# A change to a kernel

A Trainium2 kernel in raw Bass. Each change is traced through the code before it is run; then its result is given, and at the end why.

## The inputs

From the reference program:

~~~python
D_MODEL = 1024
BATCH = 1
SEQ = 256
DEPTH = 2
CHUNK = 64
D_FF = 4096
LN_EPS = 1e-5
NORM_EPS = 1e-6
H_A = 4
DK_A = 128
DV_A = 128
CONV_K = 4
A_QK = H_A * DK_A
A_V = H_A * DV_A
H_B = 4
D_B = 128
B_PREV = 8
REL_CLIP = 128
B_W = H_B * D_B
H_C = 8
HKV_C = 2
G_C = H_C // HKV_C
D_C = 64
WINDOW = 128
C_PREV = WINDOW // CHUNK
C_Q = H_C * D_C
C_KV = HKV_C * D_C
N_BRANCH = 3
IN_SPLITS = (A_QK, A_QK, A_V, H_A, H_A, A_V, B_W, B_W, B_W, C_Q, C_KV, C_KV)
D_IN = sum(IN_SPLITS)
N_EVEN = (DEPTH + 1) // 2
N_ODD = DEPTH // 2
EPS = 1e-6
ROPE_THETA = 10000.0
D_FF_2 = -(-(8 * D_MODEL) // (3 * 256)) * 256
CONV_WIDTH = D_MODEL // 2
POOL_WIDTH = D_MODEL - CONV_WIDTH
POOL_WINDOWS = (2, 4, 8, 16)
POOL_GROUP = POOL_WIDTH // len(POOL_WINDOWS)
SHORT_CONV_K = 3
EVEN_IN = 3 * CONV_WIDTH + POOL_WIDTH
HEAD_DIM = 64
NSA_WIDTH = D_MODEL // 2
NSA_HEADS = NSA_WIDTH // HEAD_DIM
NSA_KV_GROUPS = 2
GROUP_SIZE = NSA_HEADS // NSA_KV_GROUPS
KV_WIDTH = NSA_KV_GROUPS * HEAD_DIM
def setup_inputs(seed=0):
    out = dict(first_inputs(seed))
    for name, value in second_inputs(seed + 1).items():
        if name != "x":
            out[name + "_2"] = value
    return out
def setup_inputs(seed=0):
    import zlib
    import numpy as np
    out = dict(_drawn_inputs(seed))
    spreads = {}
    factors = {'b_in': 8.0,
     'a_log': 3.249,
     'gdn_norm_g': 8.0,
     'rel_bias': 8.0,
     'sinks': 8.0,
     'b_gate': 8.0,
     'q_norm_2': 8.0,
     'k_norm_2': 8.0,
     'cmp_pos_2': 6.027,
     'conf_dw_b_2': 7.311,
     'conf_ln_g_2': 4.925,
     'conf_ln_b_2': 8.0}
    for name, (base, spread) in spreads.items():
        noise = np.random.default_rng([zlib.crc32(name.encode()), seed]).standard_normal(out[name].shape)
        drawn = base * np.exp(spread * noise) if base else spread * noise
        out[name] = jnp.asarray(drawn.astype(out[name].dtype))
    for name, factor in factors.items():
        out[name] = (out[name] * factor).astype(out[name].dtype)
    return out
~~~

## The kernel

This version passes the check below. Parts that the changes do not touch are left out, as marked.

~~~python
# ... lines 1 to 4 stand in the diff
ALU = mybir.AluOpType
ACT = mybir.ActivationFunctionType
AX = mybir.AxisListType.X
F = mybir.dt.float32
R = mybir.dt.float32r
P = 128
T = 256
D = 1024
K = 1024
# ... lines 14 to 31 left out
C_CNT = C_SIN + 2 * 32
# ... lines 33 to 36 left out
def shape_constants():
    i = np.arange(P)[:, None]
    j = np.arange(P)[None, :]
    same = i // 64 == j // 64
# ... lines 41 to 57 left out
    before = np.where((i >= 64) & (j < 64), -NEG, abs(P + i - j))
# ... lines 59 to 66 left out
    seen = (n[None, :] < 15) & (n[None, :] * 16 + 31 <= pos[:, None])
    inv = 1.0 / (10000.0 ** (np.arange(0, 64, 2, dtype=np.float32) / np.float32(64)))
    ang = pos[:, None].astype(np.float32) * inv[None, :].astype(np.float32)
    for at, table in ((C_CM1, seen.astype(np.float32)), (C_CMB, np.where(seen, 0.0, NEG)),
                      (C_COS, np.cos(ang)), (C_SIN, np.sin(ang))):
        for t in range(2):
            out[:, at + 32 * t:at + 32 * t + 32] = table[t * P:(t + 1) * P]
    for g, w in enumerate((2, 4, 8, 16)):
        out[:, C_CNT + 16 * g:C_CNT + 16 * g + 16] = 1.0 / np.minimum(np.arange(16) + 1, w)
# ... lines 76 to 81 stand in the diff
    return slice(t * P, t * P + P)
def bcast(ap, *shape):
    return ap.to_broadcast(list(shape))
def over(ap, n):
    return ap.unsqueeze(2).to_broadcast([ap.shape[0], ap.shape[1], n])
def heads(ap, n):
    return ap.unsqueeze(1).to_broadcast([ap.shape[0], n, ap.shape[1]])
def flat(v):
    return v.rearrange("(r p) -> r p", p=P)
# ... lines 91 to 93 left out
    def up(self, *events, by=1):
        self.count += by
        for event in events:
            self.value[event] = self.count
        return self.handle, by
# ... lines 99 to 127 left out
        self.n, self.emptied, self.full = n, emptied, ("bank", use)
# ... lines 129 to 136 left out
        self.slots, self.after = [slot], after
        self.h, self.l = self.hi_out, self.lo_out = [self.part(v) for v in slot]
    def place_mixed(self, slot, after, mixed):
        self.slots, self.after, self.mixed = self.slots + [slot], self.after + after, mixed
# ... lines 141 to 144 left out
class Tiles:
    def __init__(self, nc, a, ctx):
# ... lines 147 to 160 left out
        self.PS = ctx.enter_context(nc.psum_tensor("PS", [P, 8, 512], F))
# ... lines 162 to 167 left out
        def at(kb, name, shape, dt=F):
# ... lines 169 to 183 left out
        self.more_slots = [tuple(at(72 + 8.125 * n + 4.0625 * m, f"W{'HL'[m]}{SPL + n}", [P, KU, UW], R) for m in range(2))
# ... lines 185 to 204 left out
    def mixer1_tiles(self, at):
# ... lines 206 to 226 left out
        self.W = {n: at(4 * i, f"g{n}", [P, 8, P]) for i, n in enumerate(("KBE", "VBT", "KDC", "UU"))}
        self.W["WT"] = at(16, "gWT", [P, 2, 8, 64])
        for i, some in enumerate((["DD", "MS0"], ["LL", "O0"], ["LT", "DS", "SSD"], ["QKD", "MS1", "O1"], ["AT"], ["BB"], ["BT"],
                                  ["PW", "BS"])):
            for n in some:
                self.W[n] = at(20 + 2 * i, f"g{n}", [P, 8, 64])
        self.WF = {n: self.W[n][:, :, :].rearrange("p h n -> p (h n)") for n in ("PW", "BB", "BT", "LT", "AT", "O0", "O1", "SSD")}
# ... lines 234 to 252 left out
    def odd_tiles(self, at):
# ... lines 254 to 282 left out
        self.MS = self.SX[:, 304:336]
    def vector_table(self):
        a = self.a
        groups = [[], [], []]
        for l in range(2):
            for key, c0, n in (("qb", 2056, 4), ("kb", 2568, 4), ("qc", 3592, 4), ("kc", 4104, 1),
                               ("qkv", 0, 12)):
                groups[0].append(((key, l), flat(a["b_in"][l, c0:c0 + n * P])))
# ... lines 291 to 338 left out
class Program:
# ... lines 340 to 342 left out
    def wait_ge(self, name, event):
        sig = self.s[name]
        value = sig.value[event] if self.counted else 0
        if self.passed.get(name, 0) < value:
            self.passed[name] = value
            self.e.wait_ge(sig.handle, value)
# ... lines 349 to 361 left out
    gd_flip = gd_flipped = gd_base = level_mask = level_first = level_mid = level_second = level_add = nothing
# ... lines 363 to 368 left out
class TensorProgram(Program):
    def emptied(self, b):
        self.wait_each(b.emptied)
# ... lines 372 to 393 left out
    def rows_part(self, u, k0, t, parts, x, first, last):
        k = self.k
        self.wait_ge("lo", u.n)
        for kk in range(u.nk):
            kt = k0 + kk
            self.wait_each(x.ready(kt, t))
            st, sp = first and kk == 0, last and kk == u.nk - 1
# ... lines 401 to 406 left out
        ended = ([u.used] if t == 1 else []) + ([bks[t].full for _, _, bks in parts] if last else [])
# ... lines 408 to 425 left out
    def seven_part(self, u, kt, hs, bks, qs, x, first, last):
# ... lines 427 to 437 left out
        if first:
            self.emptied(qs[0])
            self.emptied(qs[1])
        for b, c, (ah, al), (wh, wl), st, sp in ((qs[0], left, a11, b11, first, False), (bks[0], left, a12, b21, False, False),
                                                 (bks[0], right, s4, b22, False, False), (bks[1], left, a22, t4, False, False),
                                                 (qs[1], left, s1, t1, first, False), (qs[0], right, s2, t2, False, last),
                                                 (qs[1], right, s3, t3, False, last)):
# ... lines 445 to 448 left out
        ins.then_inc(*self.s["mm"].up(u.used, *([qs[0].full, qs[1].full] if last else [])))
# ... lines 450 to 544 left out
    def gd_rows(self, l, b):
# ... lines 546 to 548 left out
        for g in range(8):
            for r in HALVES:
                ins = self.e.matmul(k.PS[r, b.n, csl(g)], k.sc["GG"][r, g:g + 1].to_broadcast([64, 64]), k.cm["tri"][r, r],
# ... lines 552 to 560 left out
    def gd_products(self, l, j0, j1, b):
# ... lines 562 to 565 left out
        for g in range(8):
            for c, r in enumerate(HALVES):
                cols = slice(P * (g // 4) + 64 * c, P * (g // 4) + 64 * c + 64)
                ins = self.e.matmul(k.PS[r, b.n, csl(g)], k.QX[:, j0 + g % 4, cols], k.QX[:, j1 + g % 4, cols],
                                    start=True, stop=True)
        ins.then_inc(*self.s["mm"].up(b.full))
    def gd_flip(self, l, n, b):
        k = self.k
        self.wait_ge("gdn_v", (l, n))
        self.emptied(b)
        for g in range(8):
# ... lines 577 to 606 stand in the diff
        self.wait_ge("gdn_v", (l, "vbt", 1))
        for t in range(2):
            self.emptied(ub[t])
            for h in range(4):
                for r in HALVES:
                    ins = self.e.matmul(k.PS[r, ub[t].n, tsl(h)], k.W["BT"][r, 4 * t + h, :], k.W["VBT"][r, 4 * t + h, :],
                                        start=True, stop=True)
            ins.then_inc(*self.s["mm"].up(ub[t].full))
        for b in wb:
            self.emptied(b)
        for g in range(8):
            for c, r in enumerate(HALVES):
                ins = self.e.matmul(k.PS[:, wb[c].n, csl(g)], k.W["KBE"][r, g, :], k.W["BT"][r, g, :], start=True, stop=True)
        ins.then_inc(*self.s["mm"].up(wb[0].full, wb[1].full))
    def gd_state(self, l, t, c, b, ba):
        k = self.k
        r = HALVES[c]
# ... lines 624 to 626 left out
        for h in range(4):
            ins = self.e.matmul(k.PS[r, b.n, tsl(h)], k.W["WT"][:, c, 4 * t + h, :], k.SS[:, tsl(h)], start=True, stop=True)
# ... lines 629 to 634 left out
    def gd_out(self, l, t, c, bb, b):
        k = self.k
        r = HALVES[c]
        first = t == 0 and c == 0
        if first:
# ... lines 640 to 642 left out
        def new(h):
            return k.W["UU"][r, h, :] if first else k.VN[r, tsl(h)]
        if b is not None:
            self.emptied(b)
            for h in range(4):
                ins = self.e.matmul(k.PS[:, b.n, tsl(h)], k.W["KDC"][r, 4 * t + h, :], new(h), start=True, stop=True)
            ins.then_inc(*self.s["mm"].up(b.full))
        self.wait_ge("gdn_a", (l, "AT"))
        if c == 0:
            self.emptied(bb)
        for h in range(4):
            ins = self.e.matmul(k.PS[r, bb.n, tsl(h)], k.W["AT"][r, 4 * t + h, :], new(h), start=True, stop=True)
        ins.then_inc(*self.s["mm"].up((l, "out", 2 * t + c), *([bb.full] if c == 1 else [])))
# ... lines 656 to 669 left out
    def conv_taps4(self, j, p, b):
# ... lines 671 to 675 left out
        for q in range(4):
            r = slice(32 * q, 32 * q + 32)
            c0 = j % 2 * T
            ins = self.e.matmul(k.PS[r, b.n, c0:c0 + T], k.DG[p // 4][:, p % 4, q, :], k.Z4[:, 4 * j + q, p:p + T],
# ... lines 680 to 690 left out
    def cmp_hidden(self, b):
# ... lines 692 to 696 left out
        for j in range(16):
            for n, r in enumerate(HALVES):
# ... lines 699 to 720 left out
    def cmp_out(self, b):
# ... lines 722 to 725 left out
        for n in range(2):
            for g in range(2):
                for m in range(2):
                    c0 = (2 * n + g) * 64
                    ins = self.e.matmul(k.PS[:, b.n, c0:c0 + 64], k.GH[:, m, 2 * n + g].rearrange("p c n -> p (c n)"),
# ... lines 731 to 760 left out
    def odd_scores(self, I, bb):
# ... lines 762 to 765 left out
        for b in bb:
            self.emptied(b)
        for some in ([[(0, 0), (0, 1)], [(1, 0), (1, 1)]] if t else [[(0, 0)], [(0, 1)], [(1, 0)], [(1, 1)]]):
            for x, n in some:
                h = I.hs[n]
                ins = self.e.matmul(I.score(bb, x, n), k.QTT[I.rows(h), h // 2, tsl(t)],
                                    k.KTT[I.rows(h), 2 * x + h // 4, 0:nk], start=True, stop=True, skip_group_check=True)
        ins.then_inc(*self.s["mm"].up(*[b.full for b in bb]))
# ... lines 774 to 780 left out
    def odd_out(self, I, b):
# ... lines 782 to 788 left out
        for part, n in ([(part, n) for part in parts for n in range(2)] if t else
                        [(part, n) for n in range(2) for part in parts]):
            h = I.hs[n]
            if part is None:
# ... lines 793 to 796 left out
            ins = self.e.matmul(I.out(b, n), v, p, start=part == (0, 0), stop=part is None, skip_group_check=True)
# ... lines 798 to 812 left out
class ScalarProgram(Program):
# ... lines 814 to 819 left out
    def cut(self, u):
# ... lines 821 to 824 left out
        if u.seven:
            self.wait_ge("mix", (u.n, "t4"))
            self.e.activation(u.hi_out, raw, ACT.Copy).then_inc(*self.s["hi"].up((u.n, "w")))
            self.e.activation(u.h2, u.mixed.rearrange("p k n -> p (k n)"), ACT.Copy).then_inc(*self.s["hi"].up(u.n))
            return
        self.e.activation(u.hi_out, raw, ACT.Copy).then_inc(*self.s["hi"].up(u.n))
    def turn_split(self, b, hi, lo, event):
        n = hi.shape[1]
        self.wait_ge("mm", b.full)
        self.e.activation(hi, self.k.PS[:, b.n, 0:n * P].rearrange("p (k n) -> p k n", k=n),
                          ACT.Copy).then_inc(*self.s["turn_hi"].up(event))
# ... lines 836 to 842 left out
    def rms_stats(self, seq, t, rg, x_half):
        k = self.k
        o = 40 + 2 * t
        first, second = k.ST[:, o:o + 1], k.ST[:, o + 1:o + 2]
        self.wait_each(x_half[0])
        self.e.activation(k.HN[:, t, 0:512], k.X[:, t, 0:512], ACT.Square,
                          accum_out=first).then_inc(*self.s["rms_a"].up((seq, t, "sq0")))
        self.wait_ge("const_v", "eps")
        self.wait_ge("rms_a", (seq, t, "sq0"))
        self.e.activation(first, first, ACT.Identity, bias=k.eps[1e-6],
# ... lines 853 to 858 left out
        self.e.activation(second, second, ACT.Sqrt, bias=first, scale=1.0 / D).then_inc(*self.s["rms_a"].up((seq, t, "root")))
    def half_sum(self, f, seq, sl, n, part, j, b, free):
        self.wait_each(free)
        self.wait_ge("mm", b.full)
        self.e.activation(f[2 + part][:, n, j * T:j * T + T], self.k.PS[:, b.n, 0:T],
                          ACT.Copy).then_inc(*self.s["ffn_a"].up((seq, sl, n, part, j)))
# ... lines 865 to 867 left out
    def hidden_split(self, f, seq, sl, n, event):
        kt = 4 * sl + 2 * n
        self.wait_ge("ffn_v", (seq, sl, n))
        self.e.activation(f[0][:, kt:kt + 2, :], f[3][:, n, :].rearrange("p (k n) -> p k n", k=2),
                          ACT.Copy).then_inc(*self.s["turn_hi"].up(event))
    def seven_split(self, f, hs, seq, sl, n, event):
        self.wait_ge("ffn_v", (seq, sl, n, "s4"))
        w = hs[0].shape[1]
        self.e.activation(hs[0], f[2][:, n, 0:w * P].rearrange("p (k n) -> p k n", k=w), ACT.Copy).then_inc(*self.s["turn_hi"].up(event))
    def seven_ends(self, seq, half, qs, q, scale, x_ready):
        self.wait_ge("mm", qs[0].full)
        self.e.activation(q, self.k.PS[:, qs[0].n, 0:256], ACT.Copy).then_inc(*self.s["ffn_a"].up((seq, "q1", half)))
# ... lines 880 to 883 left out
    def softmax_exp(self, A):
        k = self.k
        if A.sink is not None:
# ... lines 887 to 893 left out
    def att_turned(self, A, b):
        n = len(A.blocks) * P
        self.wait_ge("mm", b.full)
        self.e.activation(A.pt[:, 0:n], self.k.PS[:, b.n, 0:n], ACT.Copy).then_inc(*self.s["att_a"].up((A.id, "pt")))
    def out_hi(self, event, b, nt, t0, t, hi, lo, rows=slice(0, P)):
        src = self.k.PS[rows, b.n, 0:nt * P].rearrange("p (k n) -> p k n", k=nt)
        self.wait_ge("mm", b.full)
        self.e.activation(hi[rows, t0:t0 + nt, tsl(t)], src, ACT.Copy).then_inc(*self.s["turn_hi"].up(event))
# ... lines 902 to 921 left out
    def conv_first(self, l, j):
        k = self.k
        self.wait_ge("proj_a", (l, "q", j))
        self.e.activation(k.QX[:, j, :], k.QP[:, j, 3:259], ACT.Copy,
# ... lines 926 to 938 left out
        self.wait_ge("gdn_v", (l, "diag", 4))
        self.wait_ge("const_v", "eps")
        self.e.activation(k.NR, k.NR, ACT.Sqrt, bias=k.eps[1e-6]).then_inc(*self.s["gdn_a"].up((l, "rs")))
    def gd_decay(self, l, b):
        k = self.k
        self.wait_ge("gdn_v", (l, "dm"))
        self.e.activation(k.W["DD"], k.W["DD"], ACT.Exp).then_inc(*self.s["gdn_a"].up((l, "dd")))
    def gd_flipped(self, l, n, to, b):
# ... lines 947 to 956 stand in the diff
            self.wait_ge("mm", ub[t].full)
            self.e.activation(k.W["UU"][:, 4 * t:4 * t + 4, :], k.PS[:, ub[t].n, :].rearrange("p (h n) -> p h n", h=4),
                              ACT.Copy).then_inc(*self.s["gdn_a"].up((l, "uu", t)))
        for c in range(2):
            self.wait_ge("mm", wb[c].full)
            self.e.activation(k.W["WT"][:, c], k.PS[:, wb[c].n, :].rearrange("p (g n) -> p g n", g=8),
                              ACT.Copy).then_inc(*self.s["gdn_a"].up((l, "wt", c)))
    def gd_sum(self, l, t, ba, bb):
        k = self.k
        self.wait_ge("gdn_v", (l, "o", t))
        for h in range(4):
            ins = self.e.activation(k.WF["PW"][:, tsl(h)], k.WF[f"O{t}"][:, tsl(h)], ACT.Square,
# ... lines 969 to 985 left out
    def mixed(self, g, b):
        k = self.k
        self.wait_ge("mm", b.full)
        self.e.activation(k.YTH[:, 4 + g, :], k.PS[:, b.n, 0:T], ACT.Copy,
                          scale=k.vec["pool_scale"][:, g:g + 1]).then_inc(*self.s["even_a"].up(("yh", 4 + g)))
    def even_values(self, t, b):
        k = self.k
        self.wait_ge("mm", b.full)
        self.e.activation(k.RV[:, t, :], k.PS[:, b.n, :], ACT.Copy).then_inc(*self.s["even_a"].up(("rv", t)))
    def channels(self, t, b):
# ... lines 996 to 998 left out
        self.e.activation(k.VP[:, :, 16 + t * P:16 + t * P + P], k.PS[:, b.n, :].rearrange("p (k n) -> p k n", k=4),
                          ACT.Copy).then_inc(*self.s["even_a"].up(("vp", t)))
    def even_part(self, part, j, b):
        k = self.k
        if part == 1:
            self.wait_ge("mm", b.full)
            self.e.activation(k.CG[:, j, :], k.PS[:, b.n, 0:T], ACT.Copy).then_inc(*self.s["even_a"].up(("cg", j)))
        if part == 0:
            self.wait_ge("even_v", ("y", j))
            self.e.activation(k.YTH[:, j, :], k.YC[:, j, :], ACT.Copy).then_inc(*self.s["even_a"].up(("yh", j)))
    def odd_kv(self, t, b):
# ... lines 1010 to 1012 left out
        self.e.activation(k.RT[t][:, 12:14, :], pv[:, 0], ACT.Copy)
        self.e.activation(k.VV[:, 2, t, :], k.PS[:, b.n, 128:256], ACT.Copy)
        self.e.activation(k.RT[t][:, 8:10, :], pv[:, 2], ACT.Copy)
        self.e.activation(k.VV[:, 0, t, :], k.PS[:, b.n, 384:512], ACT.Copy).then_inc(*self.s["odd_a"].up(("kv", t)))
    def odd_win(self, t, b):
        k = self.k
        self.wait_ge("mm", b.full)
        self.e.activation(k.RT[t][:, 10:12, :], k.PS[:, b.n, 0:128].rearrange("p (g d) -> p g d", d=64), ACT.Copy)
        self.e.activation(k.VV[:, 1, t, :], k.PS[:, b.n, 128:256], ACT.Copy)
        self.e.activation(k.SX[:, 256 + 24 * t:280 + 24 * t], k.PS[:, b.n, 256:280],
                          ACT.Sigmoid).then_inc(*self.s["odd_a"].up(("win", t), ("vv", t)))
    def rotate_norms(self, kind, h0, h1):
        k = self.k
        ms = k.MS[:, 0:24].rearrange("p (t h) -> p t h", t=2)[:, :, h0:h1]
# ... lines 1027 to 1044 left out
    def odd_q(self, t, b):
        k = self.k
        self.wait_ge("mm", b.full)
        self.e.activation(k.RT[t][:, 0:8, :], k.PS[:, b.n, :].rearrange("p (h d) -> p h d", d=64),
                          ACT.Copy).then_inc(*self.s["odd_a"].up(("rq", t)))
# ... lines 1050 to 1053 left out
    def cmp_turn(self, b):
        k = self.k
        self.wait_ge("mm", b.full)
        for m in range(2):
            self.e.activation(k.GH[:, m], k.PS[:, b.n, tsl(m)].rearrange("p (g i) -> p g i", g=4)
                              .unsqueeze(2).to_broadcast([P, 4, 4, 32]), ACT.Copy).then_inc(*self.s["odd_a"].up(("gh", m)))
    def features(self, kind, t, b):
# ... lines 1061 to 1063 left out
        self.e.activation(dst[:, :, tsl(t)], k.PS[:, b.n, :].rearrange("p (k n) -> p k n", k=4),
                          ACT.Copy).then_inc(*self.s["odd_a"].up(("qkt", kind, t)))
    def cmp_out(self, b):
# ... lines 1067 to 1069 left out
        for i in range(4):
            r = slice(32 * i, 32 * i + 32)
            self.e.activation(k.VCB[r, i], k.PS[r, b.n, 128:256].rearrange("p (g d) -> p g d", g=2),
                              ACT.Copy).then_inc(*self.s["odd_a"].up(("vcb", i)))
        kr = k.PS[:, b.n, 0:128].rearrange("p (g d) -> p g d", g=2)
        ms = k.MS[:, 24:26]
# ... lines 1076 to 1079 left out
    def cmp_keys(self, b):
        k = self.k
        self.wait_ge("mm", b.full)
        self.e.activation(k.KCT, k.PS[:, b.n, 0:256].rearrange("p (g n) -> p g n", g=2)[:, :, 0:32],
                          ACT.Copy).then_inc(*self.s["odd_a"].up("kct"))
# ... lines 1085 to 1088 left out
    def cmp_probs_turn(self, b):
        k = self.k
        self.wait_ge("mm", b.full)
        self.e.activation(k.PTC, k.PS[:, b.n, :].rearrange("p (m n) -> p m n", m=4), ACT.Copy).then_inc(*self.s["odd_a"].up("ptc"))
    def odd_turn(self, I, i, blocks, b):
        k = self.k
        c0 = i * 512
        self.wait_ge("mm", b.full)
        self.e.activation(I.pt[:, c0:c0 + 512], k.PS[:, b.n, :], ACT.Copy).then_inc(*self.s["odd_a"].up((I.id, "pt", i)))
# ... lines 1098 to 1104 left out
    def conf_back(self, t, b):
# ... lines 1106 to 1112 left out
        self.e.activation(k.OTH[:, 4:8, tsl(t)], k.ZS[:, :, tsl(t)], ACT.Copy).then_inc(*self.s["turn_hi"].up(("conf", t)))
class VectorProgram(Program):
# ... lines 1115 to 1126 left out
        up = self.s["mix"].up
# ... lines 1128 to 1146 left out
    def vectors(self, g, b):
        k = self.k
        r, c0 = k.staged[g]
        self.wait_ge("mm", b.full)
        self.e.tensor_copy(k.VEC[:, c0:c0 + r], k.PS[:, b.n, 0:r]).then_inc(*self.s["vec"].up(g))
# ... lines 1152 to 1218 left out
        up = self.s["ffn_v"].up
# ... lines 1220 to 1233 left out
    def seven_ends(self, seq, half, qs, q, scale, x_ready):
        k = self.k
        up = self.s["ffn_v"].up
        c0 = 512 * half
        q5, q6, q7 = k.PS[:, qs[1].n, 0:256], k.PS[:, qs[0].n, 256:512], k.PS[:, qs[1].n, 256:512]
        x11, x12, x21, x22 = [k.X[:, t, c:c + 256] for t in range(2) for c in (c0, c0 + 256)]
# ... lines 1240 to 1296 left out
    def z_inputs(self, l, t, b0, b1):
        k = self.k
        self.wait_ge("mm", b1.full)
        self.wait_ge("d_bias0", (l, "za"))
        self.e.tensor_tensor(k.Z[:, t, 256:512], k.PS[:, b1.n, 0:256], k.GB[:, 0, 264:520], ALU.add)
# ... lines 1302 to 1318 left out
    def softmax_max(self, A):
        if A.sink is not None:
# ... lines 1321 to 1330 left out
    def softmax_end(self, A):
        self.wait_ge("att_a", (A.id, "exp"))
        if A.sink is not None:
# ... lines 1334 to 1346 left out
        up = self.s["gdn_v"].up
# ... lines 1348 to 1360 left out
        up = self.s["gdn_v"].up
# ... lines 1362 to 1373 left out
        up = self.s["gdn_v"].up
# ... lines 1375 to 1405 left out
    def gd_diag(self, l, j0, n, b):
        k = self.k
        self.wait_ge("mm", b.full)
        self.e.tensor_tensor(k.W[n], k.PS[:, b.n, :].rearrange("p (g n) -> p g n", g=8), heads(k.half["ident"], 8),
                             ALU.mult).then_inc(*self.s["gdn_v"].up((l, "square", j0)))
        self.wait_ge("gdn_v", (l, "square", j0))
        self.e.tensor_reduce(k.NR[:, 2 * j0:2 * j0 + 8], k.W[n], AX, ALU.add).then_inc(*self.s["gdn_v"].up((l, "diag", j0)))
    def gd_factors(self, l, free):
        k = self.k
        up = self.s["gdn_v"].up
# ... lines 1416 to 1420 left out
        self.e.tensor_tensor(tok["B1"], k.sc["BE"], kn, ALU.mult).then_inc(*up((l, "b1")))
        self.e.tensor_scalar(tok["RQ"], qn, 128.0 ** -0.5, None, ALU.mult).then_inc(*up((l, "rq")))
        self.wait_ge("gdn_v", (l, "b1"))
        self.e.tensor_tensor(tok["B2"], tok["B1"], kn, ALU.mult).then_inc(*up((l, "b2")))
        self.wait_ge("gdn_v", (l, "rq"))
        self.e.tensor_tensor(tok["RQ2"], tok["RQ"], tok["RQ"], ALU.mult).then_inc(*up((l, "rq2")))
        self.wait_ge("gdn_v", (l, "b2"))
        self.wait_ge("gdn_a", (l, "ex"))
        self.e.tensor_tensor(tok["B3"], tok["B2"], k.EX[:, 0:8], ALU.mult).then_inc(*up((l, "b3")))
    def gd_decay(self, l, b):
# ... lines 1431 to 1433 left out
        self.e.scalar_tensor_tensor(out=k.W["DD"], in0=k.PS[:, b.n, :].rearrange("p (g n) -> p g n", g=8), scalar=-1.0,
# ... lines 1435 to 1437 left out
        self.e.tensor_tensor(k.W["DD"], k.W["DD"], heads(k.half["decay"], 8),
                             ALU.add).then_inc(*self.s["gdn_v"].up((l, "dm")))
    def gd_keys(self, l, t, b):
# ... lines 1441 to 1445 left out
        self.e.tensor_tensor(k.W["KBE"][:, g4, :], kv, over(k.tok["B3"][:, g4], P), ALU.mult)
        self.e.tensor_tensor(k.W["KDC"][:, g4, :], kv, over(k.EX[:, 8 + 4 * t:12 + 4 * t], P),
                             ALU.mult).then_inc(*self.s["gdn_v"].up((l, "kdc", t)))
    def gd_values(self, l, t, b):
# ... lines 1450 to 1452 left out
        self.wait_ge("gdn_v", (l, "b1"))
        self.e.tensor_tensor(k.W["VBT"][:, g4, :], k.PS[:, b.n, :].rearrange("p (h n) -> p h n", h=4),
                             over(k.tok["B1"][:, g4], P), ALU.mult).then_inc(*self.s["gdn_v"].up((l, "vbt", t)))
    def gd_lower(self, l, b1):
        k = self.k
        kk = k.PS[:, b1.n, :].rearrange("p (g n) -> p g n", g=8)
        self.wait_ge("gdn_a", (l, "dd"))
        self.wait_ge("gdn_g", (l, "bs"))
        self.e.tensor_tensor(k.W["DS"], k.W["DD"], k.W["BS"], ALU.mult).then_inc(*self.s["gdn_v"].up((l, "ds")))
        self.wait_ge("gdn_v", (l, "ds"))
        self.wait_ge("mm", b1.full)
        self.e.tensor_tensor(k.W["LL"], kk, k.W["DS"], ALU.mult).then_inc(*self.s["gdn_v"].up((l, "LL")))
    def gd_attend(self, l, b):
# ... lines 1466 to 1468 left out
        self.e.tensor_tensor(k.W["QKD"], k.PS[:, b.n, :].rearrange("p (g n) -> p g n", g=8), k.W["DD"],
                             ALU.mult).then_inc(*self.s["gdn_v"].up((l, "QKD")))
    def gd_base(self, l, n, src):
        k = self.k
        to, mask = {"bb": ("BB", "m1"), "bt": ("BT", "t1")}[n]
        self.wait_ge("gdn_v", (l, "LL"))
        if n == "bt":
            self.wait_ge("gdn_a", (l, "LT"))
        self.e.scalar_tensor_tensor(out=k.W[to], in0=k.W[src], scalar=-1.0, in1=heads(k.half[mask], 8), op0=ALU.mult,
# ... lines 1478 to 1492 stand in the diff
        self.wait_ge("mm", b.full)
        self.wait_ge("gdn_a", (l, "uu", t))
        self.e.scalar_tensor_tensor(out=k.VN[r, :].rearrange("p (h n) -> p h n", h=4),
                                    in0=k.PS[r, b.n, :].rearrange("p (h n) -> p h n", h=4), scalar=-1.0,
                                    in1=k.W["UU"][r, 4 * t:4 * t + 4, :], op0=ALU.mult,
                                    op1=ALU.add).then_inc(*self.s["gdn_v"].up((l, "vn", 2 * t + c)))
    def gd_update(self, l, t, c, b):
        k = self.k
# ... lines 1501 to 1503 left out
        else:
            self.wait_ge("mm", (l, "seen", 2 * t + c))
            self.wait_ge("gdn_g", (l, "ssd", 2 * t + c))
            ins = self.e.tensor_tensor(k.SS, k.PS[:, b.n, :], k.WF["SSD"], ALU.add)
        ins.then_inc(*self.s["gdn_v"].up((l, "state", 2 * t + c)))
    def gd_sum(self, l, t, ba, bb):
        k = self.k
        o = k.WF[f"O{t}"]
        self.wait_ge("mm", bb.full)
        r = slice(0, P) if t else HALVES[1]
        if t == 0:
            self.e.tensor_copy(o[0:64, :], k.PS[0:64, bb.n, :])
# ... lines 1516 to 1519 left out
        self.e.tensor_tensor(o[r, :], k.PS[r, bb.n, :], o[r, :], ALU.add).then_inc(*self.s["gdn_v"].up((l, "o", t)))
    def gd_norm(self, l, t):
        k = self.k
        up = self.s["gdn_v"].up
        g4 = slice(4 * t, 4 * t + 4)
        v, o = k.tok["RT"][:, g4], k.WF[f"O{t}"]
# ... lines 1526 to 1568 left out
    def pooled(self, g):
# ... lines 1570 to 1582 left out
        c0 = C_CNT + 16 * g
# ... lines 1584 to 1587 left out
        self.e.tensor_tensor(k.PL[:, g, 0:16], cur[:, 16:32], k.CO[:, c0:c0 + 16],
# ... lines 1589 to 1625 left out
    def rotate_norms(self, kind, h0, h1):
        k = self.k
        up = self.s["odd_v"].up
        ms = k.MS[:, 0:24].rearrange("p (t h) -> p t h", t=2)[:, :, h0:h1]
# ... lines 1630 to 1645 left out
        up = self.s["odd_v"].up
# ... lines 1647 to 1680 left out
    def cmp_norm(self, b):
        k = self.k
        up = self.s["odd_v"].up
        kr = k.PS[:, b.n, 0:128].rearrange("p (g d) -> p g d", g=2)
        ms, kn = k.MS[:, 24:26], k.KCN[:, :, 0, :]
# ... lines 1686 to 1698 left out
        up = self.s["odd_v"].up
# ... lines 1700 to 1713 left out
        up = self.s["odd_v"].up
# ... lines 1715 to 1735 left out
    def odd_max(self, I, bb):
        k = self.k
        self.wait_ge("d_const", "landed")
        for i, (A, b) in enumerate(zip(I.views, bb)):
# ... lines 1740 to 1770 left out
        up = self.s["odd_v"].up
# ... lines 1772 to 1785 left out
class GpsimdProgram(Program):
# ... lines 1787 to 1840 left out
    def gd_factors(self, l, free):
        k = self.k
        self.wait_ge("gdn_v", (l, "b2"))
        self.wait_each(free)
        self.e.tensor_tensor(k.W["BS"], over(k.tok["B2"], 64), heads(k.half["strict"], 8),
                             ALU.mult).then_inc(*self.s["gdn_g"].up((l, "bs")))
    def level_mask(self, l, n, sz):
# ... lines 1848 to 1850 left out
        if n:
            self.wait_ge("mm", (l, "first", n - 1))
        self.e.tensor_tensor(k.W[f"MS{n % 2}"], k.W["LT"], heads(k.half[f"t{sz}"], 8),
                             ALU.mult).then_inc(*self.s["gdn_g"].up((l, "ms", n)))
    def gd_state(self, l, t, c, b, ba):
# ... lines 1856 to 1859 left out
        self.e.tensor_tensor(k.WF["SSD"].rearrange("p (h n) -> p h n", h=4), k.SS.rearrange("p (h n) -> p h n", h=4),
# ... lines 1861 to 1959 left out
class SyncProgram(Program):
# ... lines 1961 to 1965 left out
    def load(self, u, before):
        if before is not None:
# ... lines 1968 to 1981 left out
class Item:
# ... lines 1983 to 1988 left out
        self.at = [k.SX[:, o + 2 * i:o + 2 * i + 20] for i in range(2)]
# ... lines 1990 to 1992 left out
    def score(self, bb, x, n):
        c0 = x * self.nk if self.t else (2 * x + n) * P
        return self.k.PS[:, bb[n if self.t else 0].n, c0:c0 + self.nk]
# ... lines 1996 to 1999 left out
def wsrc(w, k0, nk, c0, nc_):
    return w[k0 * P:(k0 + nk) * P, c0:c0 + nc_].rearrange("(k p) n -> p k n", p=P)
# ... lines 2002 to 2004 left out
class Walk:
# ... lines 2006 to 2011 left out
        self.more = False
# ... lines 2013 to 2018 left out
    def load(self, n):
        if self.units is None or n >= len(self.units) or n in self.loaded:
# ... lines 2021 to 2023 left out
    def cut(self, n):
        if self.units is None or n >= len(self.units) or n in self.cuts:
# ... lines 2026 to 2028 left out
        if len(some) < (2 if u.seven else 1) or u.seven and self.mix_free is None:
# ... lines 2030 to 2038 left out
        if n + 1 < len(self.units) and self.units[n + 1].seven and n + 1 in self.loaded and self.mix_free is not None:
# ... lines 2040 to 2048 left out
    def take(self, src, seven=0):
        n = self.taken
        self.taken += 1
        if self.units is None:
# ... lines 2053 to 2061 left out
    def ahead(self, count, n=None):
        n = self.taken if n is None else n
# ... lines 2064 to 2067 left out
    def free(self, u):
        if self.units is not None:
# ... lines 2070 to 2075 left out
        self.more = False
        self.slots = [s for s in self.slots if s[0] not in self.k.more_slots]
    def bank(self):
        n, emptied = self.banks.pop(0)
        self.uses += 1
        return Bank(n, self.uses, emptied)
    def drop(self, b, *events):
        self.banks.append((b.n, list(events)))
# ... lines 2084 to 2118 left out
    def rows(self, w, nk, c0, parts, x, order=None, first_n=2, last_n=2):
# ... lines 2120 to 2127 left out
        for size in sizes:
            held = [(k0, self.take(wsrc(w, k0, min(KU, nk - k0), c0, wide))) for k0 in k0s[g:g + size]]
# ... lines 2130 to 2138 left out
    def cols(self, w, c0, nt, bks, x, steps=1):
        for k0 in range(0, 8, KU):
            u = self.take(wsrc(w, k0, KU, c0, nt * P))
# ... lines 2142 to 2146 left out
    def tiles(self, w, c0, bks, x):
        held = [(k0, self.take(wsrc(w, k0, 4, c0, 256))) for k0 in (0, 4)]
# ... lines 2149 to 2155 left out
    def down(self, w, nk, half, bks, qs, x, hs, last_n, ends):
# ... lines 2157 to 2167 left out
        first, done = True, 0
        for group in groups:
# ... lines 2170 to 2180 left out
            for t in range(2):
                for m, (k0, u) in enumerate(held):
                    if m == (len(held) - 1 if t == 0 else min(1, len(held) - 1)):
                        self.late()
                    self.e.rows_part(u, k0, t, [(0, 512, bks)], x, first and m == 0, group is late and m == len(held) - 1)
# ... lines 2186 to 2188 left out
            first = False
    def out_rows(self, w, nk, x, scale, ln, order=None, first_n=2, hs=None):
# ... lines 2191 to 2215 left out
        if hs:
            self.xt_until = self.taken + nk // KU * 2 - last_n
            qs = [self.bank(), self.bank()]
            yield from self.down(w, nk, 0, bks, qs, x, hs, 2, ends(0, qs))
        else:
            yield from self.rows(w, nk, 0, [(0, 512, bks)], x, order, first_n=first_n)
# ... lines 2222 to 2259 left out
    def ffn(self, wg, wu, wd, cg, cu, nf, scale, ln):
# ... lines 2261 to 2288 left out
        def group(sl, n):
            for part, (wm, c0) in enumerate(((wg, cg), (wu, cu))):
                bks = [self.bank(), self.bank()]
                for m, _ in enumerate(self.tiles(wm, c0 + 512 * sl + 256 * n, bks, self.x)):
# ... lines 2293 to 2318 left out
        self.slots += [(slot, [("mm", self.last_tile)]) for slot in k.xt_slots]
# ... lines 2320 to 2341 left out
    def attend(self, gens, fill):
        live, n = [], 0
        while gens or live:
# ... lines 2345 to 2347 left out
            live = [g for g in live if next(g, self) is not self]
# ... lines 2349 to 2422 left out
    def mixer1(self, l):
# ... lines 2424 to 2432 left out
        for part, c0 in enumerate((2056, 2568)):
            bks = [self.bank() for _ in range(4)]
            run(self.cols(w_in, c0, 4, bks, self.x))
# ... lines 2436 to 2464 left out
        def ending(gen, last, act):
            for n, _ in enumerate(gen):
                if n == last:
                    act()
                yield
        def inputs_a():
            for part in (0, 1, None, 2):
                if part is None:
                    b0, b1 = [self.bank(), self.bank()], [self.bank(), self.bank()]
                    def inputs_z():
                        for t in range(2):
                            e.z_inputs(l, t, b0[t], b1[t])
                            self.drop(b1[t], ("proj_v", (l, "z", t)))
                            self.drop(b0[t], ("proj_v", (l, "ba", t)))
                    yield from ending(self.rows(w_in, 8, 1536, [(0, 264, b0), (264, 256, b1)], self.x), 7, inputs_z)
# ... lines 2480 to 2482 left out
                yield from self.cols(w_in, 512 * part, 4, bks, self.x, steps=2)
# ... lines 2484 to 2514 left out
        def branch(i, n, x):
            for half in range(2):
                g = [self.bank(), self.bank()]
                yield from self.rows(a["w_gate"][l], 8, n * D + half * 512, [(0, 512, g)], self.x)
# ... lines 2519 to 2522 left out
                yield from self.rows(a[f"w_br_{i}"][l], 4, half * 512, [(0, 512, y)], x)
# ... lines 2524 to 2530 left out
        def others():
            yield from branch("b", 1, Operand(*k.OH["b"], lambda kt, t: done["b"]))
# ... lines 2533 to 2536 left out
            for half in range(2):
                g = [self.bank(), self.bank()]
                yield from self.rows(a["w_gate"][l], 8, half * 512, [(0, 512, g)], self.x)
# ... lines 2540 to 2565 left out
    def delta(self, l, fill, ot, free):
# ... lines 2567 to 2575 left out
        b1, b = self.bank(), self.bank()
        e.gd_products(l, 4, 4, b1)
        e.gd_diag(l, 4, "DS", b1)
# ... lines 2579 to 2583 left out
        b2, bk = self.bank(), [self.bank(), self.bank()]
        e.gd_products(l, 0, 4, b2)
# ... lines 2586 to 2588 left out
        e.gd_lower(l, b1)
        self.drop(b1, ("gdn_v", (l, "LL")))
        e.gd_attend(l, b2)
        self.drop(b2, ("gdn_v", (l, "QKD")))
        e.gd_base(l, "bb", "LL")
        fill(3)
        b1, b2 = self.bank(), self.bank()
        e.gd_flip(l, "LL", b1)
        e.gd_flipped(l, "LL", "LT", b1)
        self.drop(b1, ("gdn_a", (l, "LT")))
        e.gd_flip(l, "QKD", b2)
        e.gd_flipped(l, "QKD", "AT", b2)
        self.drop(b2, ("gdn_a", (l, "AT")))
        e.gd_keys(l, 0, bk[0])
        self.drop(bk[0], ("gdn_v", (l, "kdc", 0)))
        e.gd_base(l, "bt", "LT")
        fill(2)
        e.gd_keys(l, 1, bk[1])
        self.drop(bk[1], ("gdn_v", (l, "kdc", 1)))
        for t in range(2):
            b = self.bank()
            e.gd_turn(l, 8, t, b)
            e.gd_values(l, t, b)
            self.drop(b, ("gdn_v", (l, "vbt", t)))
# ... lines 2613 to 2629 stand in the diff
        e.gd_apply(l, ub, wb)
        e.gd_applied(l, ub, wb)
        for n in range(2):
            self.drop(ub[n], ("gdn_a", (l, "uu", n)))
        for n in range(2):
            self.drop(wb[n], ("gdn_a", (l, "wt", n)))
        fill(4)
        for t in range(2):
            bb = self.bank()
            ba = None
            for c in range(2):
# ... lines 2641 to 2651 left out
                e.gd_out(l, t, c, bb, b)
# ... lines 2653 to 2656 left out
            e.gd_sum(l, t, ba, bb)
            self.drop(ba, ("gdn_v", (l, "of", t)))
            self.drop(bb, ("gdn_v", (l, "o", t)))
        e.gd_norm(l, 1)
        ot[0] = self.turn_hl(lambda i: k.WF["O0"][:, tsl(i)], 4, 0, *k.OH["a"], 0, [[("gdn_v", (l, "gated", 0))]])
        fill(4)
        ot[1] = self.turn_hl(lambda i: k.WF["O1"][:, tsl(i)], 4, 1, *k.OH["a"], 0, [[("gdn_v", (l, "gated", 1))]])
# ... lines 2664 to 2700 left out
    def mixer_odd(self):
# ... lines 2702 to 2712 left out
        def project(c0, wd, first_n=2):
            bks = [self.bank(), self.bank()]
            run(self.rows(w, 8, c0, [(0, wd, bks)], self.x, first_n=first_n))
# ... lines 2716 to 2802 left out
        def item(n, t, hs):
# ... lines 2804 to 2806 left out
            bb = [self.bank() for _ in range(t + 1)]
            e.odd_scores(I, bb)
            I.views = []
            for i, b in enumerate(bb):
# ... lines 2811 to 2816 left out
            e.odd_max(I, bb)
            yield
            for i, A in enumerate(I.views):
                e.softmax_exp(A)
                self.drop(bb[i], ("att_a", (A.id, "exp")))
# ... lines 2822 to 2886 left out
        up, conv, live, tick, ticks = upper(), convolve(), [], 0, 0
        outs = 0
        while gens or live or conv:
# ... lines 2890 to 2896 left out
            live = [g for g in live if next(g, self) is not self]
            if up:
                if next(up, self) is self:
                    up = None
            elif conv:
                for _ in range(2):
                    if conv and next(conv, self) is self:
# ... lines 2904 to 2910 left out
    def out_odd(self, x):
# ... lines 2912 to 2916 left out
        def part(half, t, u, k0, last):
            if (half, t) not in bks:
                bks[half, t] = self.bank()
            e.rows_part(u, k0, t, [(0, 512, {t: bks[half, t]})], x, k0 == 0, last)
# ... lines 2921 to 3023 left out
def kernel(**inputs):
    import numpy as _np
    import concourse.bacc as _bacc
    from concourse import mybir as _mybir
    from concourse.bass_utils import run_bass_kernel_spmd as _run
# ... lines 3029 to 3038 left out
~~~

## The check

Each version is built for the chip and then run in the instruction-level simulator with its race detector on. The run must end, and the outputs must be finite and agree with the reference within bounds. A version can fail by a data race, a semaphore race, a deadlock, NaN or inf, wrong values, a read of memory that it has not written, or a refusal by the build. The simulator fills memory that was never written with NaN and refuses most reads of bytes that still belong to an earlier tile.

## Change 1, to the kernel above

~~~diff
--- before.py
+++ after.py
@@ -1,4 +1,5 @@
 from contextlib import ExitStack
+from itertools import product
 import numpy as np
 import concourse.bass as bass
 from concourse import mybir
@@ -76,6 +77,8 @@
     out[:, C_QUAD:C_QUAD + 32] = i % 32 == np.arange(32)[None, :]
     return out
 HALVES = [slice(0, 64), slice(64, P)]
+CROSSED = [(HALVES[0], HALVES[1]), (HALVES[1], HALVES[0])]
+QUADRANTS = [(r, r) for r in HALVES] + CROSSED
 def csl(g):
     return slice(g * 64, g * 64 + 64)
 def tsl(t):
@@ -577,30 +580,35 @@
             for r in HALVES:
                 ins = self.e.matmul(k.PS[r, b.n, csl(g)], k.W[n][r, g, :], k.ident[r, r], start=True, stop=True)
         ins.then_inc(*self.s["mm"].up(b.full))
-    def level_first(self, l, n, b):
-        k = self.k
+    def level_first(self, l, n, b, bx):
+        k = self.k
+        self.emptied(bx)
         self.wait_ge("gdn_g", (l, "ms", n))
         self.wait_ge("gdn_v", (l, "bb", n))
         self.emptied(b)
-        for g in range(8):
-            for r in HALVES:
-                ins = self.e.matmul(k.PS[r, b.n, csl(g)], k.W[f"MS{n % 2}"][r, g, :], k.W["BB"][r, g, :], start=True, stop=True)
-        ins.then_inc(*self.s["mm"].up(b.full, (l, "first", n)))
-    def level_second(self, l, n, b1, b2):
+        for g, (r, to) in product(range(4), QUADRANTS):
+            g, bank = (g, b) if r is to else (g + 4, bx)
+            ins = self.e.matmul(k.PS[to, bank.n, csl(g)], k.W[f"MS{n % 2}"][r, g, :], k.W["BB"][r, g, :], start=True, stop=True)
+        ins.then_inc(*self.s["mm"].up(b.full, bx.full, (l, "first", n)))
+    def level_second(self, l, n, b1, b2, last):
         k = self.k
         self.wait_ge("gdn_a", (l, "pw", n))
         self.wait_ge("gdn_v", (l, "bt", n))
-        if b1 is not None:
+        self.emptied(b2)
+        if last:
             self.emptied(b1)
-            for g in range(8):
-                for r in HALVES:
-                    ins = self.e.matmul(k.PS[r, b1.n, csl(g)], k.W["BT"][r, g, :], k.W["PW"][r, g, :], start=True, stop=True)
-            ins.then_inc(*self.s["mm"].up(b1.full))
-        self.emptied(b2)
-        for g in range(8):
-            for r in HALVES:
-                ins = self.e.matmul(k.PS[r, b2.n, csl(g)], k.W["PW"][r, g, :], k.W["BT"][r, g, :], start=True, stop=True)
-        ins.then_inc(*self.s["mm"].up(b2.full))
+            for g, (r, to) in product(range(4), QUADRANTS):
+                g, bank = (g, b1) if r is to else (g + 4, b2)
+                ins = self.e.matmul(k.PS[to, bank.n, csl(g)], k.W["PW"][r, g, :], k.W["BT"][r, g, :], start=True, stop=True)
+            ins.then_inc(*self.s["mm"].up(b1.full, b2.full))
+            return
+        self.emptied(b1)
+        for g, (r, to) in product(range(8), QUADRANTS):
+            if r is to:
+                ins = self.e.matmul(k.PS[to, b1.n, csl(g)], k.W["BT"][r, g, :], k.W["PW"][r, g, :], start=True, stop=True)
+            else:
+                ins = self.e.matmul(k.PS[to, b2.n, csl(g)], k.W["PW"][r, g, :], k.W["BT"][r, g, :], start=True, stop=True)
+        ins.then_inc(*self.s["mm"].up(b1.full, b2.full))
     def gd_apply(self, l, ub, wb):
         k = self.k
         self.wait_ge("gdn_v", (l, "bt", 5))
@@ -947,10 +955,13 @@
         k = self.k
         self.wait_ge("mm", b.full)
         self.e.activation(k.WF[to], k.PS[:, b.n, :], ACT.Copy).then_inc(*self.s["gdn_a"].up((l, to)))
-    def level_mid(self, l, n, b):
-        k = self.k
-        self.wait_ge("mm", b.full)
-        self.e.activation(k.WF["PW"], k.PS[:, b.n, :], ACT.Copy).then_inc(*self.s["gdn_a"].up((l, "pw", n)))
+    def level_mid(self, l, n, b, bx):
+        k = self.k
+        self.wait_ge("mm", b.full)
+        self.e.activation(k.WF["PW"][:, 0:256], k.PS[:, b.n, 0:256], ACT.Copy)
+        for r, to in CROSSED:
+            ins = self.e.activation(k.WF["PW"][r, 256:512], k.PS[to, bx.n, 256:512], ACT.Copy)
+        ins.then_inc(*self.s["gdn_a"].up((l, "pw", n)))
     def gd_applied(self, l, ub, wb):
         k = self.k
         for t in range(2):
@@ -1478,15 +1489,21 @@
                                     op1=ALU.mult).then_inc(*self.s["gdn_v"].up((l, n, "masked")))
         self.wait_ge("gdn_v", (l, n, "masked"))
         self.e.tensor_tensor(k.W[to], k.W[to], heads(k.half["ident"], 8), ALU.add).then_inc(*self.s["gdn_v"].up((l, n, 0)))
-    def level_add(self, l, n, b1, b2):
-        k = self.k
-        if b1 is not None:
+    def level_add(self, l, n, b1, b2, last):
+        k = self.k
+        if not last:
             self.wait_ge("mm", b1.full)
             self.e.scalar_tensor_tensor(out=k.WF["BB"], in0=k.PS[:, b1.n, :], scalar=-1.0, in1=k.WF["BB"], op0=ALU.mult,
                                         op1=ALU.add).then_inc(*self.s["gdn_v"].up((l, "bb", n + 1)))
         self.wait_ge("mm", b2.full)
-        self.e.scalar_tensor_tensor(out=k.WF["BT"], in0=k.PS[:, b2.n, :], scalar=-1.0, in1=k.WF["BT"], op0=ALU.mult,
-                                    op1=ALU.add).then_inc(*self.s["gdn_v"].up((l, "bt", n + 1)))
+        c0 = 256 if last else 0
+        if last:
+            self.e.scalar_tensor_tensor(out=k.WF["BT"][:, 0:c0], in0=k.PS[:, b1.n, 0:c0], scalar=-1.0, in1=k.WF["BT"][:, 0:c0],
+                                        op0=ALU.mult, op1=ALU.add)
+        for r, to in CROSSED:
+            ins = self.e.scalar_tensor_tensor(out=k.WF["BT"][r, c0:512], in0=k.PS[to, b2.n, c0:512], scalar=-1.0,
+                                              in1=k.WF["BT"][r, c0:512], op0=ALU.mult, op1=ALU.add)
+        ins.then_inc(*self.s["gdn_v"].up((l, "bt", n + 1)))
     def gd_new(self, l, t, c, b):
         k = self.k
         r = HALVES[c]
@@ -2613,17 +2630,16 @@
         fill(2)
         for n, sz in enumerate((2, 4, 8, 16, 32)):
             e.level_mask(l, n, sz)
-            b = self.bank()
-            e.level_first(l, n, b)
+            b1, b2, last = self.bank(), self.bank(), sz == 32
+            e.level_first(l, n, b1, b2)
             fill(2)
-            e.level_mid(l, n, b)
-            self.drop(b, ("gdn_a", (l, "pw", n)))
-            b1 = self.bank() if sz < 32 else None
-            b2 = self.bank()
-            e.level_second(l, n, b1, b2)
-            e.level_add(l, n, b1, b2)
-            if b1 is not None:
-                self.drop(b1, ("gdn_v", (l, "bb", n + 1)))
+            e.level_mid(l, n, b1, b2)
+            for b in (b1, b2):
+                self.drop(b, ("gdn_a", (l, "pw", n)))
+            b1, b2 = self.bank(), self.bank()
+            e.level_second(l, n, b1, b2, last)
+            e.level_add(l, n, b1, b2, last)
+            self.drop(b1, ("gdn_v", (l, "bt" if last else "bb", n + 1)))
             self.drop(b2, ("gdn_v", (l, "bt", n + 1)))
             fill(2)
         ub, wb = [self.bank(), self.bank()], [self.bank(), self.bank()]
~~~

### Trace

1. The hunks in order.
- Import of `product`.
- `CROSSED` = (half 0→1, half 1→0); `QUADRANTS` = two straight pairs plus `CROSSED`.
- Tensor `level_first`: second bank `bx`; g 0..3 straight into `b`, g 4..7 crossed into `bx`; one `mm` increment.
- Tensor `level_second`: new `last` branch; otherwise straight products into `b1`, crossed into `b2`; one increment for both.
- Scalar `level_mid`: three copies into `PW`, two of them from the opposite partition half; increment of `gdn_a` on the last.
- Vector `level_add`: `BT` updated per half from the opposite half of `b2`; with `last`, columns 0:256 from `b1`.
- `delta`: two banks per level for `level_first`, two for `level_second`, new drop events.

2. `level_first` run by hand. `product(range(4), QUADRANTS)` gives 16 trips. `QUADRANTS` holds the same slice objects as `HALVES`, so `r is to` is true for the first two pairs only. The rebinding of `g` lasts one trip, since the tuple unpack resets it.
- Trips 0, 1: g=0, `PS[0:64, b, 0:64]` and `PS[64:128, b, 0:64]`.
- Trips 2, 3: g=4, operands from 0:64 into `PS[64:128, bx, 256:320]`; operands from 64:128 into `PS[0:64, bx, 256:320]`.
- Trips 14, 15: g=7, `bx` columns 448:512.
So `b` holds columns 0:256 on all 128 partitions, `bx` holds 256:512 with halves swapped.

3. Is the crossed matmul legal? lhsT and rhs both start at `r`; the output starts at `to`, 0 or 64. The Trainium skill (TensorE: Matmul & The Clock Gate) states that the row tile follows the operands' start partition and the column tile follows the output's start partition, at 0/32/64/96. Tiles (0,64) and (64,0) meet that. K=64, M=64, N=64 fp32 fit one bank.

4. Do two row tiles now collide in one bank? The Trainium skill (PSUM — Partial Sum Buffer) states that two TensorE writes from different row tiles of one tiling mode into one bank × quadrant raise a collision. In `bx`, row tile 0 writes partitions 64:128 only and row tile 64 writes 0:64 only. In `b`, row tile 0 writes 0:64 and row tile 64 writes 64:128. Each bank × quadrant sees a single row tile, which is what the split into two banks secures. Every matmul has `start=True, stop=True`, so no accumulation depends on written-bits.

5. `level_mid` reads. `PS[:, b.n, 0:256]` was written in trips with `r is to`. For r=0:64, to=64:128: `PW[0:64, 256:512]` takes `PS[64:128, bx, 256:512]`, the product of operand half 0, g 4..7. That undoes the swap. Both reads fall on written bytes. The wait is `self.wait_ge("mm", b.full)`; `up(b.full, bx.full, ...)` assigns both events the same count, so it covers `bx`. The increment sits on the last matmul, and matmuls complete in program order per that TensorE page.

6. The three scalar copies write disjoint parts of `PW`: all partitions 0:256, then each half 256:512. No same-engine overlap. The increment is on the third only; the ScalarE queue is strict FIFO, and the printed `odd_kv` signals four copies into several tiles with one final increment that later readers wait on. Input start 64 with output start 0, 64 partitions each, quadrant-aligned: the Trainium skill does not say that this shift is refused, and each operand carries its own start address. This remains the open build risk. Overwriting `PW` at level n+1 follows `mm` of `level_first` n+1, which completes after `level_second` n read `PW`.

7. `level_second`, not last: 32 trips. Straight trips write BTᵀ·PW into `b1[to, csl(g)]` for g 0..7, all 512 columns, both halves, identical to before. Crossed trips write PWᵀ·BT of operand half r into `b2[to, csl(g)]`, g 0..7. Last (n=4): g 0..3 straight into `b1` columns 0:256, g 4..7 crossed into `b2` columns 256:512, both PWᵀ·BT. Row-tile ownership per quadrant is as in step 4. Both `emptied(b1)` and `emptied(b2)` precede the first write on each path.

8. `level_add`, n=0..3: c0=0. `BB` update reads `b1` whole after `b1.full`. Then `BT[0:64, 0:512]` −= `PS[64:128, b2, :]`, `BT[64:128]` −= `PS[0:64, b2, :]`: the swap is undone. n=4: c0=256; `BT[:, 0:256]` from `b1[:, 0:256]`, then each half 256:512 from `b2`. `b2.full` equals `b1.full` in count, so reading `b1` after the `b2.full` wait is ordered. All read columns are written. The writes are mutually disjoint and the in-place operands are identical patterns. Only one input is in PSUM. The only SBUF input `in1` starts where `out` starts, so the rule on two SBUF inputs in different quadrants (the Trainium skill, VectorE: DVE Perf Modes) is not triggered; the scalar is an immediate.

9. Does merging the increments order Vector's write of `BB`/`BT` against PE reads? Vector writes `BB` after `b1.full`, now issued after all 32 matmuls; `level_first` n read `BB` earlier. `BT` is written after the last PE read of `BT` in that level. Vector's earlier write of `BT` at level n−1 is covered through PE: `self.wait_ge("gdn_v", (l, "bt", n))` precedes the matmuls whose completion Vector waits on.

10. Events. `("bb", n)` waited for n 0..4: `gd_base` raises 0, `level_add` raises 1..4 for n 0..3. `("bt", 5)` is raised at n=4 and waited in `gd_apply`. At the last level `b1` is dropped on `("bt", 5)`, which follows its read; `("bb", 5)` is never named. `bx` is dropped on `("pw", n)`, after its two reads. `("first", n)` still fires for `level_mask`. `gdn_v` increment counts per level are unchanged: two, and one at the last.

11. Bank pressure. Two banks are now held across `fill(2)` instead of one. Earlier in `delta`, `b1`, `b2`, and two `bk` are taken together, and `bk[1]` is held across `fill(3)` along with `bk[0]`; `fill(3)` thus runs with two banks held already. The body of `fill` is left out. `self.emptied(bx)` comes first on PE, but its events were recorded at an earlier drop by work earlier in the walk, so no cycle forms from it. The changed bank rotation reaches later users only through `drop` events.

12. Weighing. Values, coverage and `gdn_v` increment counts match the old code; no unordered access was found. The riskiest new access is the partition-crossed read `k.PS[to, bx.n, 256:512]` into `k.WF["PW"][r, 256:512]`, ordered by `up(b.full, bx.full, (l, "first", n))` and written in full by the crossed trips. Remaining risks are a build refusal of the shift or a bank shortage in `fill`. The version is expected to pass.

Verdict before the run: it passes the check (chance of passing: 82 in 100).

### Result

The version passed the check. It also gave the right result on a Trainium2 chip.

## Why change 1 passed

A near version failed with a data race:

~~~text
PsumBankConflict: PSUM bank conflict (core 0): PE WRITE(PS) and the earlier PE WRITE(PS) both use PSUM bank 1, partitions 64-95, and nothing orders them: the earlier instruction is PE instruction #2595 and engine PE is only synchronized with PE instructions through #2561. PSUM collision: two Tensor Engine matmuls from different row tiles (stationary operands at SBUF partitions 64 and 0, tiling mode 64x64) write the same PSUM bank quadrant (partitions 64-127 and 64-127) without ordering. The PE array runs different row tiles of one tiling mode concurrently; on trn2 this is NRT error 1004 (PSUM_COLLISION) at 4 or more fp32 columns per matmul and silently wrong sums at 1-2 columns.
[cut]
~~~

From that version to this one (the hunks that bear on the fault; 2 others are left out):

~~~diff
--- before.py
+++ after.py
@@ -581,23 +581,25 @@
                 ins = self.e.matmul(k.PS[r, b.n, csl(g)], k.W[n][r, g, :], k.ident[r, r], start=True, stop=True)
         ins.then_inc(*self.s["mm"].up(b.full))
-    def level_first(self, l, n, b):
-        k = self.k
+    def level_first(self, l, n, b, bx):
+        k = self.k
+        self.emptied(bx)
         self.wait_ge("gdn_g", (l, "ms", n))
         self.wait_ge("gdn_v", (l, "bb", n))
         self.emptied(b)
         for g, (r, to) in product(range(4), QUADRANTS):
-            g = g if r is to else g + 4
-            ins = self.e.matmul(k.PS[to, b.n, csl(g)], k.W[f"MS{n % 2}"][r, g, :], k.W["BB"][r, g, :], start=True, stop=True)
-        ins.then_inc(*self.s["mm"].up(b.full, (l, "first", n)))
-    def level_second(self, l, n, b1, b2):
+            g, bank = (g, b) if r is to else (g + 4, bx)
+            ins = self.e.matmul(k.PS[to, bank.n, csl(g)], k.W[f"MS{n % 2}"][r, g, :], k.W["BB"][r, g, :], start=True, stop=True)
+        ins.then_inc(*self.s["mm"].up(b.full, bx.full, (l, "first", n)))
+    def level_second(self, l, n, b1, b2, last):
         k = self.k
         self.wait_ge("gdn_a", (l, "pw", n))
         self.wait_ge("gdn_v", (l, "bt", n))
         self.emptied(b2)
-        if b1 is None:
+        if last:
+            self.emptied(b1)
             for g, (r, to) in product(range(4), QUADRANTS):
-                g = g if r is to else g + 4
-                ins = self.e.matmul(k.PS[to, b2.n, csl(g)], k.W["PW"][r, g, :], k.W["BT"][r, g, :], start=True, stop=True)
-            ins.then_inc(*self.s["mm"].up(b2.full))
+                g, bank = (g, b1) if r is to else (g + 4, b2)
+                ins = self.e.matmul(k.PS[to, bank.n, csl(g)], k.W["PW"][r, g, :], k.W["BT"][r, g, :], start=True, stop=True)
+            ins.then_inc(*self.s["mm"].up(b1.full, b2.full))
             return
         self.emptied(b1)
@@ -2629,15 +2631,14 @@
         for n, sz in enumerate((2, 4, 8, 16, 32)):
             e.level_mask(l, n, sz)
-            b = self.bank()
-            e.level_first(l, n, b)
+            b1, b2, last = self.bank(), self.bank(), sz == 32
+            e.level_first(l, n, b1, b2)
             fill(2)
-            e.level_mid(l, n, b)
-            self.drop(b, ("gdn_a", (l, "pw", n)))
-            b1 = self.bank() if sz < 32 else None
-            b2 = self.bank()
-            e.level_second(l, n, b1, b2)
-            e.level_add(l, n, b1, b2)
-            if b1 is not None:
-                self.drop(b1, ("gdn_v", (l, "bb", n + 1)))
+            e.level_mid(l, n, b1, b2)
+            for b in (b1, b2):
+                self.drop(b, ("gdn_a", (l, "pw", n)))
+            b1, b2 = self.bank(), self.bank()
+            e.level_second(l, n, b1, b2, last)
+            e.level_add(l, n, b1, b2, last)
+            self.drop(b1, ("gdn_v", (l, "bt" if last else "bb", n + 1)))
             self.drop(b2, ("gdn_v", (l, "bt", n + 1)))
             fill(2)
~~~

The weak point is the pair of crossed matmuls: operands from `r`, output to the other half `to`. The rule comes from the message and from the Trainium skill (PSUM — Partial Sum Buffer): unordered TensorE writes from different row tiles of one tiling mode must not share a bank × quadrant.

`g, bank = (g, b) if r is to else (g + 4, bx)` keeps this right. In `b`, partitions 64:128 are written only from operands at 64; in `bx`, only from operands at 0. The `last` branch splits `b1` and `b2` the same way, and `delta` supplies the second bank. The original loops were safe because `k.PS[r, b.n, csl(g)]` used the operands' own `r`.

The near version wrote `k.PS[to, b.n, csl(g)]` for all four pairs. Trip 1 (operands at 64, columns 0:64) and trip 2 (operands at 0, columns 256:320) both hit partitions 64:128 of one bank. This matches "SBUF partitions 64 and 0" and "64-127"; the pair is likely in the first `level_first`. At 64 columns the message gives error 1004 on trn2 (not run).

The same page quotes the vendor as forbidding a shared bank outright; the message checks per quadrant. This version shares banks across halves and gave the right result on the chip.

The trace in hindsight. Step 4 decided it: one row tile per bank × quadrant, secured by the second bank. It did not weigh the vendor's stricter whole-bank wording. Step 12 named the crossed read of `bx` as riskiest; the near run points to the crossed matmul writes of step 4 instead. Step 6 closed the single `gdn_a` increment on queue order and on the `odd_kv` precedent; the race detector raised nothing. Step 11 rested partly on `fill`, whose body is left out. The result settles both open doubts: the build accepts the 64-partition shift between input and output, and enough banks remain during `fill(2)`.

To carry over. When a change sends a matmul's output to a partition half other than its operands' half, list for each PSUM bank × quadrant which operand start partitions write it with no wait in between. In one tiling mode, two different starts in one bank × quadrant need another bank or quadrant, or a wait or an explicit drain, even at disjoint columns.
